# A change to a kernel

A Trainium2 kernel in raw Bass. Each change is traced through the code before it is run; then its result is given, and at the end why.

## The inputs

From the reference program:

~~~python
D_MODEL = 1024
BATCH = 1
SEQ = 512
DEPTH = 1
CHUNK = 64
D_MIX = D_MODEL
LRU_WIDTH = D_MIX // 4
LRU_HEADS = 4
LRU_HEAD_DIM = LRU_WIDTH // LRU_HEADS
CONV_WIDTH = 4
LRU_C = 8.0
FOX_WIDTH = D_MIX // 2
FOX_HEAD_DIM = 64
FOX_HEADS = FOX_WIDTH // FOX_HEAD_DIM
Q_BLOCK = 128
RWKV_WIDTH = D_MIX - LRU_WIDTH - FOX_WIDTH
RWKV_HEAD_DIM = 64
RWKV_HEADS = RWKV_WIDTH // RWKV_HEAD_DIM
DECAY_RANK = 32
AAA_RANK = 32
GATE_RANK = 64
N_GROUPS = 4
EXPERTS_PER_GROUP = 4
N_EXPERTS = N_GROUPS * EXPERTS_PER_GROUP
TOP_K = 2
D_EXPERT = 256
NORM_EPS = 1e-6
GN_EPS = 64e-5
LRU_COLS = 2 * LRU_WIDTH
FOX_COLS = 3 * FOX_WIDTH + FOX_HEADS
RWKV_COLS = 3 * RWKV_WIDTH + DECAY_RANK + AAA_RANK + GATE_RANK
D_IN = LRU_COLS + FOX_COLS + RWKV_COLS
DEPTH_2 = 2
CHUNK_2 = 128
RET_HEADS = 4
RET_QK_DIM = 128
RET_V_DIM = 256
RET_QK_WIDTH = RET_HEADS * RET_QK_DIM
RET_V_WIDTH = RET_HEADS * RET_V_DIM
GMLP_GROUPS = 4
GMLP_WIDTH = D_MODEL
GMLP_GROUP_DIM = GMLP_WIDTH // GMLP_GROUPS
def setup_inputs(seed=0):
    out = dict(first_inputs(seed))
    for name, value in second_inputs(seed + 1).items():
        if name != "x":
            out[name + "_2"] = value
    return out
def setup_inputs(seed=0):
    import zlib
    import numpy as np
    out = dict(_drawn_inputs(seed))
    spreads = {}
    factors = {'lru_ba': 8.0,
     'lru_bx': 8.0,
     'lru_norm_g': 3.165,
     'fox_qnorm_g': 3.039,
     'fox_knorm_g': 4.147,
     'fox_norm_g': 3.015,
     'rwkv_w2': 8.0,
     'rwkv_a0': 3.407,
     'rwkv_kk': 4.609,
     'rwkv_ka': 3.477,
     'rwkv_ln_g': 5.893,
     'rwkv_ln_b': 8.0,
     'norm2_g': 3.059,
     'router_gb': 3.899,
     'router_eb': 5.293,
     'b_ada_2': 3.19,
     'norm1_2': 8.0,
     'norm2_2': 6.185,
     'bs_gmlp_2': 4.513,
     'vnorm_gmlp_2': 28.388,
     'b_pool_2': 51.645,
     'pool_scale_2': 3.768,
     'final_norm_2': 7.975}
    for name, (base, spread) in spreads.items():
        noise = np.random.default_rng([zlib.crc32(name.encode()), seed]).standard_normal(out[name].shape)
        drawn = base * np.exp(spread * noise) if base else spread * noise
        out[name] = __import__('jax').numpy.asarray(drawn.astype(out[name].dtype))
    for name, factor in factors.items():
        out[name] = (out[name] * factor).astype(out[name].dtype)
    return out
~~~

## The kernel

This version passes the check below. Parts that the changes do not touch are left out, as marked.

~~~python
from contextlib import ExitStack, contextmanager
import concourse.bass as bass
import numpy as np
from concourse import mybir
F32 = mybir.dt.float32
F32R = mybir.dt.float32r
I32 = mybir.dt.int32
ALU = mybir.AluOpType
ACT = mybir.ActivationFunctionType
AX = mybir.AxisListType
P = 128
TOK = 512
TB = TOK // P
D = 1024
KT = D // P
SLAB_COLS = 256
SLAB = KT * SLAB_COLS
EPS = 1e-6
GN_EPS = 64e-5
IN1_PAIRS, OUT1_PAIRS = 6, 2
# ... lines 21 to 27 left out
LAYERS = 2
L_Q, L_K, L_V, L_G = 0, 1, 2, 4
L_VS, L_BR0, L_U, L_P, L_BR1 = 6, 8, 12, 14, 16
L_POOL, L_Y2 = 20, 22
L_WOUT, L_FF = 25, 27
# ... lines 33 to 40 left out
CH = 64
# ... lines 42 to 64 left out
INVERSE_LEVELS = 5
# ... lines 66 to 76 left out
class Steps:
    def __init__(self, eng, done):
        self.eng, self.done, self.n, self.own = eng, done, 0, 0
# ... lines 80 to 82 left out
    def __call__(self, ins, sem=None, value=None):
# ... lines 84 to 87 left out
        else:
            ins.then_inc(sem, 1)
            self.eng.wait_ge(sem, value)
    @contextmanager
    def loop(self, count, steps):
        base = self.n + self.own
        with self.eng.Fori(0, count) as i:
            self.n, self.own = base + i * steps, 0
            yield i
            assert self.own == steps, (self.own, steps)
        self.n, self.own = base + count * steps, 0
def build(nc, t):
    with ExitStack() as whole:
# ... lines 101 to 104 left out
        def sem(name):
            return whole.enter_context(nc.semaphore(name))
        lead = sb("lead", [P, 224])
        xT = sb("xT", [P, KT, TOK])
        h_hi = sb("h_hi", [P, KT, TOK], F32R)
        h_lo = sb("h_lo", [P, KT, TOK], F32R)
        raw = [sb(f"raw{j}", [P, SLAB]) for j in range(2)]
        w_hi = [sb(f"w_hi{j}", [P, SLAB], F32R) for j in range(2)]
        w_lo = [sb(f"w_lo{j}", [P, SLAB], F32R) for j in range(2)]
        T = sb("T", [P, 4, TOK])
        ident = sb("ident", [P, P])
# ... lines 116 to 120 left out
        raw_loaded = [sem(f"raw_loaded{j}") for j in range(2)]
        w_hi_ready = [sem(f"w_hi_ready{j}") for j in range(2)]
        w_lo_ready = [sem(f"w_lo_ready{j}") for j in range(2)]
        slab_done = [sem(f"slab_done{j}") for j in range(2)]
        slab_out = [sem(f"slab_out{j}") for j in range(2)]
        steps = {}
        loops_begun = sem("loops_begun")
        scalar_steps, vector_steps = sem("scalar_steps"), sem("vector_steps")
        x_loaded = [sem(f"x_loaded{n}") for n in range(4)]
        vec_loaded, out_stored = sem("vec_loaded"), sem("out_stored")
        ada_loaded = [sem(f"ada_loaded{n}") for n in range(ADA_RING)]
        ada_used, c_row_loaded, c_row_ready = sem("ada_used"), sem("c_row_loaded"), sem("c_row_ready")
# ... lines 133 to 138 stand in the diff
            return vec[rows, V1[name].start + i:V1[name].start + i + 1]
        def inner(eng, count):
            eng.sem_inc(loops_begun, 1)
            return eng.Fori(0, count)
        def split(act, m, j):
            act.wait_ge(raw_loaded[j], 16 * m + 16)
            if not isinstance(m, int) or m > 0:
                act.wait_ge(slab_done[j], m)
            act.copy(w_hi[j][:], raw[j][:]).then_inc(w_hi_ready[j], 1)
        def split_next(act, m, j):
            split(act, m + j, 1 - j)
        def remainder(pool, m, j):
# ... lines 151 to 156 stand in the diff
                pe.wait_ge(slab_out[j], m)
        def slab_rows(pe, m, j, hi, lo, ready=None):
            slab_starts(pe, m, j)
            for k in range(KT):
                if ready is not None:
                    pe.wait_ge(ready[0], ready[1] + k + 1)
                slab_piece(pe, j, k, hi, lo)
        def slab_piece(pe, j, k, hi, lo, at=None):
            for f in range(2):
                cols = slice(k * SLAB_COLS + f * P, k * SLAB_COLS + f * P + P)
                out = pd[(2 * j if at is None else at) + f][:]
                pe.matmul(out, w_hi[j][:, cols], hi[:, k], start=(k == 0), stop=False)
                pe.matmul(out, w_hi[j][:, cols], lo[:, k], start=False, stop=False)
                last = pe.matmul(out, w_lo[j][:, cols], hi[:, k], start=False, stop=(k == KT - 1))
            if k == KT - 1:
                last.then_inc(slab_done[j], 1)
# ... lines 173 to 186 left out
        def norm_squares(act, sq, parts):
            for n in parts:
                act.activation(sq[:, 2 * n:2 * n + 2], xT[:, 2 * n:2 * n + 2], ACT.Square).then_inc(norm_sq, 1)
# ... lines 190 to 193 left out
        def norm_roots(act, u):
            act.wait_ge(norm_sum, u + 1)
            act.activation(T[:, 0, 0:TB], px[0][:, 0:TB], ACT.Sqrt, bias=EPS, scale=1.0 / D).then_inc(norm_root, 1)
        def norm_hi_part(act, u, sq, shift):
            for k in range(KT):
                act.wait_ge(norm_val, 8 * u + k + 1)
# ... lines 200 to 248 left out
        def slabs_to_x_scalar(act, m, sq, u, rotated=False):
# ... lines 250 to 257 left out
            act.wait_ge(raw_loaded[1], 16 * (m + 2) + 16)
            act.wait_ge(half_done, u - 2)
# ... lines 260 to 269 stand in the diff
            for f, ready in ((0, (half_split, e + 1)), (1, (w_hi_ready[1], m + 1))):
                pool.wait_ge(*ready)
                ins = pool.tensor_tensor(by_half(w_lo[1], f), by_half(raw[1], f), by_half(w_hi[1], f).bitcast(F32),
                                         ALU.subtract)
            ins.then_inc(w_lo_ready[1], 1)
# ... lines 275 to 278 left out
        def norm_vector(dve, v, u, sq, gain, shift=None):
            spread_root(dve, u)
            for step in range(KT + 1):
                if step < KT:
                    dve.scalar_tensor_tensor(sq[:, step], xT[:, step], gain(step), px[3][:], ALU.mult,
                                             ALU.mult).then_inc(norm_val, 1)
# ... lines 285 to 296 left out
        W = over("W", w_hi[0], 0, [P, 2 * KT, TOK])
# ... lines 298 to 301 left out
        Y = sb("Y", [P, KT, TOK])
# ... lines 303 to 326 left out
        xc, lr, li, la, lb = (W[:, n:n + 2] for n in (0, 2, 4, 6, 8))
        lh = lr
        lru_sqr = W[:, 4:6]
        ln_c, ln_v = M[:, 32:34], M[:, 34:36]
# ... lines 331 to 337 stand in the diff
        probs, probsT = H[:, 12:16], M[:, 4:8]
# ... lines 339 to 352 left out
        def stage_sem(name):
            stage_sems.append(nc.alloc_semaphore(name=name))
            return stage_sems[-1]
        c_loaded = stage_sem("c_loaded")
        shifted, lora_in, lora_w, lora_a, lora_g = (stage_sem(n) for n in (
            "shifted", "lora_in", "lora_w", "lora_a", "lora_g"))
        dec_out, gate_a, gate_g = stage_sem("dec_out"), stage_sem("gate_a"), stage_sem("gate_g")
        kk_raw, kk_sq, kk_sum, kk_root = stage_sem("kk_raw"), stage_sem("kk_sq"), stage_sem("kk_sum"), stage_sem("kk_root")
        bonus_in, bonus_sum, cum_ready, prev_ready = (stage_sem(n) for n in (
            "bonus_in", "bonus_sum", "cum_ready", "prev_ready"))
        decays, scaled = stage_sem("decays"), stage_sem("scaled")
        tr_done, tr_out = stage_sem("tr_done"), stage_sem("tr_out")
        gram_done, gram_out, x0_out, x0_ready = (stage_sem(n) for n in (
            "gram_done", "gram_out", "x0_out", "x0_ready"))
        ct_ready, ct_x, ct_x_out, x_ct_x, x_next = (stage_sem(n) for n in (
            "ct_ready", "ct_x", "ct_x_out", "x_ct_x", "x_next"))
        seq_w, seq_w_out, seq_u, seq_u_out, seq_s, seq_s_out, seq_o, seq_o_out = (stage_sem(n) for n in (
            "seq_w", "seq_w_out", "seq_u", "seq_u_out", "seq_s", "seq_s_out", "seq_o", "seq_o_out"))
        ln_mean, ln_cen, ln_sq, ln_var, ln_root, y_rwkv = (stage_sem(n) for n in (
            "ln_mean", "ln_cen", "ln_sq", "ln_var", "ln_root", "y_rwkv"))
        lru_xc, lru_gates, lru_acts, lru_sqrt_in, lru_b, lru_val, lru_sq, lru_sum, lru_root, y_lru = (
            stage_sem(n) for n in ("lru_xc", "lru_gates", "lru_acts", "lru_sqrt_in", "lru_b", "lru_val",
                             "lru_sq", "lru_sum", "lru_root", "y_lru"))
        lru_gelu = stage_sem("lru_gelu")
        qk_inv, qk_spread = stage_sem("qk_inv"), stage_sem("qk_spread")
        qk_sq, qk_sum, qk_root, qk_ready, fl_soft, negc_ready = (stage_sem(n) for n in (
            "qk_sq", "qk_sum", "qk_root", "qk_ready", "fl_soft", "negc_ready"))
        sc_done, sc_max, sc_exp, sc_tr, sc_tr_out, sc_pv = (stage_sem(n) for n in (
            "sc_done", "sc_max", "sc_exp", "sc_tr", "sc_tr_out", "sc_pv"))
        fox_sq, fox_root, fox_scaled, fox_turned, y_fox, fl_in = (stage_sem(n) for n in (
            "fox_sq", "fox_root", "fox_scaled", "fox_turned", "y_fox", "fl_in"))
        qk_norm, sc_inv, o_out = (stage_sem(n) for n in ("qk_norm", "sc_inv", "o_out"))
        q_moved, qz_zero, c_row_first_loaded, c_row_first_ready = (stage_sem(n) for n in (
            "q_moved", "qz_zero", "c_row_first_loaded", "c_row_first_ready"))
# ... lines 387 to 393 stand in the diff
        turn_bank, spread_bank, out_bank = (px[1], pd[3]), (px[3], pd[0]), (px[3], pd[2])
# ... lines 395 to 399 left out
        def _(sp):
# ... lines 401 to 403 left out
            sp.dma_start(ident[:], t["ident"]).then_inc(vec_loaded, 16)
            sp.dma_start(vec[:, 0:V1_COLS], t["vec1"]).then_inc(vec_loaded, 16)
            for j in range(2):
                sp.dma_start(raw[j][:], t["slabs"][j]).then_inc(raw_loaded[j], 16)
# ... lines 408 to 414 left out
            for m in range(1, 3):
                for j in range(2):
                    sp.wait_ge(w_lo_ready[j], m)
                    sp.dma_start(raw[j][:], t["slabs"][2 * m + j]).then_inc(raw_loaded[j], 16)
# ... lines 419 to 421 left out
            with sp.Fori(3, IN1_PAIRS + 1) as m:
                for j in range(2):
                    sp.wait_ge(w_lo_ready[j], m)
                    sp.dma_start(raw[j][:], t["slabs"][bass.ds(2 * m + j, 1)]).then_inc(raw_loaded[j], 16)
# ... lines 426 to 431 left out
        def _(pool):
            pool.memset(fl[:], 0.0).then_inc(fl_in, 1)
            with pool.Fori(0, IN1_PAIRS) as m:
                for j in range(2):
                    remainder(pool, m, j)
# ... lines 437 to 442 stand in the diff
            pool.wait_ge(qz_ones, 1)
            pool.memset(H[0:1, 1:8:2], 1.0).then_inc(qz_ones, 1)
            pool.wait_ge(qz_ones, 2)
            remainder(pool, IN1_PAIRS, 0)
        @block.tensor
        def _(pe):
# ... lines 449 to 463 left out
            for n, (rows, done) in enumerate(((slice(0, 32), lora_w), (slice(32, 64), lora_a))):
# ... lines 465 to 467 left out
                last.then_inc(done, 1)
# ... lines 469 to 521 left out
            def first_product(n):
# ... lines 523 to 526 left out
                if n >= TB:
                    pe.wait_ge(x_next, n - TB + 1)
# ... lines 529 to 532 left out
            def second_products(n):
                b = n % TB
                pe.wait_ge(ct_x_out, n + 1)
                if n >= 2:
                    pe.wait_ge(x_next, n - 1)
# ... lines 538 to 559 left out
            def qk_sums(n):
                i = (n + 4) % 8
                pe.wait_ge(qk_sq, n + 1)
                pe.matmul(pd[0][0:16], halves[:, 16 - 2 * i:32 - 2 * i], sq_qk[n], start=(n == 0),
                          stop=(n == 7)).then_inc(qk_sum, 1)
            def lru_gate(n):
                name, j = ("lru_wa", "lru_wx")[n // 2], n % 2
                pe.wait_ge(lru_xc, j + 1)
                pe.matmul(gate_bank[n][:], cc(name)[:, j * P:(j + 1) * P], xc[:, j],
                          start=True, stop=True).then_inc(lru_gates, 1)
# ... lines 570 to 575 stand in the diff
                pe.matmul(spread_bank[p % 2][:], spread[:, n * P:(n + 1) * P], qk_rstd,
                          start=True, stop=True).then_inc(qk_spread, 1)
            def chunk_w(c):
                b, u = c // 2, c % 2
                rows, toks = slice(u * CH, (u + 1) * CH), slice(c * CH, (c + 1) * CH)
                pe.wait_ge(seq_s_out, c + 1)
                for j in range(2):
                    pe.matmul(seq_wu[rows, j * P:(j + 1) * P], QR[:, j, 0, toks], S_bd[c % 2][:, j * P:(j + 1) * P],
                              start=(j == 0), stop=False, skip_group_check=True)
                for h in range(HEADS):
                    last = pe.matmul(seq_wu[rows, h * CH:(h + 1) * CH], G[:, item(h, b), 256:384][:, rows],
                                     v_tok[:, b, h * CH:(h + 1) * CH], start=False, stop=(h == HEADS - 1),
                                     skip_group_check=True)
                last.then_inc(seq_w, 1)
            def out_cols(h):
                return slice((h // 2) * CH, (h // 2 + 1) * CH)
            def chunk_known(c):
                b, u = c // 2, c % 2
                rows = slice(u * CH, (u + 1) * CH)
                if c:
                    pe.wait_ge(seq_o_out, c)
                for j in range(2):
                    pe.matmul(seq_so[:, j * P:(j + 1) * P], k_tok[rows, b, j * P:(j + 1) * P],
                              v_tok[rows, b, j * P:(j + 1) * P], start=(j == 0), stop=False,
                              skip_group_check=True)
            def chunk_o(c):
                b, u = c // 2, c % 2
                rows, toks = slice(u * CH, (u + 1) * CH), slice(c * CH, (c + 1) * CH)
                pe.wait_ge(seq_s_out, c + 2)
                for j in range(2):
                    pe.matmul(seq_so[:, out_cols(2 * j)], S_bd[c % 2][:, j * P:(j + 1) * P], QR[:, j, 1, toks],
                              start=(j == 0), stop=False, skip_group_check=True)
                for h in range(HEADS):
                    pe.matmul(seq_so[64 * (h % 2):64 * (h % 2) + 64, out_cols(h)],
                              v_tok[:, b, h * CH:(h + 1) * CH], G[:, item(h, b), 384:512][:, rows],
                              start=False, stop=False, skip_group_check=True)
                for h in range(HEADS):
                    last = pe.matmul(seq_so[64 * (h % 2):64 * (h % 2) + 64, out_cols(h)],
                                     U_sb[:, h * CH:(h + 1) * CH], G[:, item(h, b), 128:256][:, rows],
                                     start=False, stop=(h == HEADS - 1), skip_group_check=True)
                last.then_inc(seq_o, 1)
            def chunk_u(c):
                b, u = c // 2, c % 2
                rows = slice(u * CH, (u + 1) * CH)
                pe.wait_ge(seq_w_out, c + 1)
                for h in range(HEADS):
                    last = pe.matmul(seq_wu[rows, 256 + h * CH:256 + (h + 1) * CH],
                                     XT[:, b, h * P:(h + 1) * P][:, rows],
                                     W_sb[:, h * CH:(h + 1) * CH], start=(h == 0), stop=(h == HEADS - 1),
                                     skip_group_check=True)
                last.then_inc(seq_u, 1)
            def chunk_s(c):
                b, u = c // 2, c % 2
                rows = slice(u * CH, (u + 1) * CH)
                pe.wait_ge(seq_u_out, c + 1)
                for j in range(2):
                    last = pe.matmul(seq_so[:, j * P:(j + 1) * P], b_tok[rows, b, j * P:(j + 1) * P],
# ... lines 633 to 666 stand in the diff
                for j in range(2):
                    pe.matmul((seq_wu, seq_so)[j][:], blk[:], OT[:, j], start=True, stop=True).then_inc(ln_mean, 1)
# ... lines 669 to 676 left out
            def lru_sums(j):
                pe.wait_ge(lru_sq, j + 1)
                for b in range(TB):
                    last = pe.matmul(seq_wu[:, b:b + 1], lru_sqr[:, j, b * P:(b + 1) * P], ones[:, 0:1],
                                     start=False, stop=(j == 1 and b == TB - 1), skip_group_check=True)
                if j == 1:
                    last.then_inc(lru_sum, 1)
# ... lines 684 to 699 left out
            def scores(n):
# ... lines 701 to 705 left out
                if n == 0:
                    pe.wait_ge(qz_ones, 2)
# ... lines 708 to 715 left out
                pe.matmul(out[:, keys - P:keys], ident[:], maskneg, start=False, stop=True).then_inc(sc_done, 1)
# ... lines 717 to 739 left out
            for n in range(len(UNITS) + 3):
# ... lines 741 to 749 left out
                if c < NCH:
                    chunk_u(c)
                    chunk_known(c)
                if n >= 3:
                    weigh(n - 3)
                if c < NCH:
                    chunk_s(c)
                if n == 6:
# ... lines 758 to 765 stand in the diff
                    spread_ln(n - 25)
# ... lines 767 to 774 left out
        def _(act):
# ... lines 776 to 857 left out
            def squares(n):
                if n < 4:
                    src = k_att[:, n]
                elif n < 6:
                    src = q_tmp[:, n - 4]
                else:
                    src = q_raw[:, n - 4]
                act.activation(sq_qk[n], src, ACT.Square).then_inc(qk_sq, 1)
            for n in range(TB * INVERSE_LEVELS):
# ... lines 867 to 869 left out
                act.copy(YS[:, n % 2], pd[n % 2][:]).then_inc(ct_x_out, 1)
# ... lines 871 to 888 left out
                if n == 5:
                    act.wait_ge(negc_ready, 1)
                    store_late(4, 0, lru_x)
                    split_next(act, 4, 1)
                if n == 10:
                    store_late(4, 1, lru_g)
                    split_next(act, 5, 0)
                if n == 15:
# ... lines 897 to 902 stand in the diff
                        act.activation(gelu[:, j], lru_g[:, j], ACT.Gelu_apprx_tanh).then_inc(lru_gelu, 1)
            act.wait_ge(x_next, TB * INVERSE_LEVELS)
            store_late(5, 1, q_raw[:, 2:4])
            for j in range(2):
                act.wait_ge(slab_out[j], IN1_PAIRS)
            def gate(n):
                dst, bias = ((lr, "lru_ba"), (li, "lru_bx"))[n // 2]
                act.wait_ge(lru_gates, n + 1)
                act.activation(dst[:, n % 2], gate_bank[n][:], ACT.Sigmoid, bias=v1(bias, n % 2)).then_inc(lru_acts, 1)
            def per_head(p):
                n = SPREADS[p]
                act.wait_ge(qk_norm, p + 1)
                if n < 4:
# ... lines 916 to 918 left out
                    act.copy(qz(2 * n + 1)[64:128], q_raw[64:128, n]).then_inc(qk_ready, 1)
                else:
                    act.copy(kz(2 * n - 7), k_att[:, n - 4]).then_inc(qk_ready, 1)
            def lb_root(j):
                act.wait_ge(lru_sqrt_in, j + 1)
                act.activation(lb[:, j], lb[:, j], ACT.Sqrt, scale=2.0).then_inc(lru_b, 1)
            def decay(j):
                act.wait_ge(lru_acts, 2)
                act.activation(la[:, j], lr[:, j], ACT.Exp, scale=small[:, 18 + j:19 + j])
                act.activation(lb[:, j], lr[:, j], ACT.Tanh, scale=small[:, 16 + j:17 + j]).then_inc(lru_b, 1)
            def chunk_out(c):
# ... lines 930 to 945 stand in the diff
            for p in range(2, 8):
                per_head(p)
            def copy_turned(n):
# ... lines 949 to 952 left out
                act.copy(probsT[:, n % 4, 0:keys], turn_bank[n % 2][:, 0:keys]).then_inc(sc_tr_out, 1)
# ... lines 954 to 967 left out
            for n in range(len(UNITS) + 4):
# ... lines 969 to 977 left out
                if BESIDE + n <= NCH:
                    chunk_out(BESIDE + n - 1)
                if n == len(UNITS):
                    act.preload_act_table(ACT.Sqrt)
                if 2 <= n < len(UNITS) + 2:
# ... lines 983 to 1001 stand in the diff
                    act.activation(small[:, 64:68], small[:, 64:68], ACT.Sqrt, bias=EPS, scale=1.0 / 256)
                    act.activation(small[:, 68:84], small[:, 68:84], ACT.Sqrt, bias=GN_EPS,
                                   scale=1.0 / CH).then_inc(ln_root, 1)
                if n == 26:
                    act.wait_ge(y_lru, 2)
                    split_next(act, IN1_PAIRS - 1, 1)
            block_roots(2, 2)
        @block.vector
        def _(dve):
# ... lines 1011 to 1103 left out
            for n in range(TB * INVERSE_LEVELS):
# ... lines 1105 to 1113 left out
                if n == 15:
                    dve.wait_ge(slab_out[0], 5)
                    dve.wait_ge(slab_done[0], IN1_PAIRS)
# ... lines 1117 to 1119 left out
            dve.memset(W_sb, 0.0)
            dve.memset(U_sb, 0.0)
# ... lines 1122 to 1130 stand in the diff
                v(dve.tensor_scalar(lb_sum[:, j], lb[:, j], 1.0, None, ALU.add))
            def lb_over(j, u):
                v(dve.reciprocal(lb_sum[:, j, half[u]], lb_sum[:, j, half[u]]))
            def lb_product(j):
                v(dve.tensor_tensor(lb[:, j], lb[:, j], lb_sum[:, j], ALU.mult), lru_sqrt_in, j + 1)
            def qk_inverse(u):
                dve.wait_ge(qk_root, 1)
                ins = dve.reciprocal(qk_rstd[:, half[u]], qk_rstd[:, half[u]])
                if u == 0:
                    v(ins)
                else:
                    v(ins, qk_inv, 1)
            def normalise(p):
                n = SPREADS[p]
                dve.wait_ge(qk_spread, p + 1)
                to, gain = (q_raw[:, n], small[:, 30:31]) if n < 4 else (k_att[:, n - 4], v1("fox_kn"))
                v(dve.scalar_tensor_tensor(to, to, gain, spread_bank[p % 2][:], ALU.mult, ALU.mult), qk_norm, p + 1)
            def lru_input(j):
                dve.wait_ge(lru_acts, 3 + j)
                v(dve.tensor_tensor(li[:, j], li[:, j], xc[:, j], ALU.mult))
# ... lines 1151 to 1158 left out
            def chunk_w_out(c):
                rows = slice((c % 2) * CH, (c % 2 + 1) * CH)
                dve.wait_ge(seq_w, c + 1)
                v(dve.tensor_copy(W_sb[rows], seq_wu[rows, 0:256]), seq_w_out, c + 1)
            def chunk_u_out(c):
                rows = slice((c % 2) * CH, (c % 2 + 1) * CH)
                dve.wait_ge(seq_u, c + 1)
                if c:
                    dve.wait_ge(seq_o, c)
                v(dve.tensor_copy(U_sb[rows], seq_wu[rows, 256:512]), seq_u_out, c + 1)
                for j in range(2):
                    last = dve.tensor_scalar(S_old[:, j * P:(j + 1) * P], S_bd[c % 2][:, j * P:(j + 1) * P],
                                             d_end[:, j, c:c + 1], None, ALU.mult)
                v(last)
            def chunk_s_out(c):
                dve.wait_ge(seq_s, c + 1)
                for j in range(2):
                    for u in range(2):
                        head, cols = slice(64 * u, 64 * u + 64), slice(j * P + 64 * u, j * P + 64 * u + 64)
                        last = dve.scalar_tensor_tensor(S_bd[(c + 1) % 2][head, cols], seq_so[head, cols],
# ... lines 1179 to 1200 stand in the diff
                  ln_cen, j + 1)
            def rwkv_out(j):
# ... lines 1203 to 1217 left out
            for n in range(len(UNITS) + 1):
# ... lines 1219 to 1232 left out
                        dve.wait_ge(o_out, p - 3)
                    v(dve.reciprocal(small[:, 40 + p % 4:41 + p % 4], small[:, 36 + p % 4:37 + p % 4]), sc_inv, p + 1)
# ... lines 1235 to 1260 stand in the diff
                    block_inverses(0, 2)
                    dve.wait_ge(ln_root, 1)
# ... lines 1263 to 1286 left out
        O = Y
# ... lines 1288 to 1387 left out
        def add_to_x(dve, v, m, j, tile, gate=None, half=None):
# ... lines 1389 to 1407 left out
        def _(sp):
# ... lines 1409 to 1474 left out
            for j in range(2):
                sp.wait_ge(w_lo_ready[j], PAIRS)
                sp.dma_start(raw[j][:], t["slabs"][2 * PAIRS + j]).then_inc(raw_loaded[j], 16)
        @block.gpsimd
        def _(pool):
# ... lines 1480 to 1486 left out
            for l in range(LAYERS):
                L = LAYERS_AT + LAYER_PAIRS * l
                remainder(pool, L, 0)
                if l:
# ... lines 1491 to 1497 stand in the diff
                remainder_halves(pool, L + L_FF, 2 * l)
                with pool.Fori(L + L_FF + 1, L + LAYER_PAIRS) as m:
                    for j in range(2):
                        remainder(pool, m, j)
            remainder(pool, PAIRS, 0)
            remainder_halves(pool, PAIRS, 2 * LAYERS - 1)
        @block.tensor
        def _(pe):
            router_w = vec[:, V1["router_w"]].rearrange("p (k n) -> p k n", k=KT)
            blocks = [slice(b * P, (b + 1) * P) for b in range(TB)]
            def logit_piece(k):
                pe.wait_ge(norm_val, KT + k + 1)
# ... lines 1510 to 1598 left out
            def gate_up(x, part):
                i = x // PER_GROUP
                hi, lo = hidden_in(i)
# ... lines 1602 to 1628 left out
            def down(x):
# ... lines 1630 to 1636 left out
                for kt in range(2):
                    hi, lo = hidT_hi[x % 2][:, kt * P:(kt + 1) * P], hidT_lo[x % 2][:, kt * P:(kt + 1) * P]
# ... lines 1639 to 1671 left out
            for f in range(KT):
                put_back(f, TB - 1).then_inc(back_done, 1)
# ... lines 1674 to 1680 stand in the diff
                    for n in range(4):
                        slab_rows(pe, L + at + n // 2, n % 2, hi, lo, ready if n == 0 else None)
                def branch(at, y_at):
                    with inner(pe, 4) as i:
                        slab_rows(pe, L + at + i, 0, h_hi, h_lo)
# ... lines 1686 to 1758 left out
                def pool_slab(n):
# ... lines 1760 to 1763 left out
                    for gi in range(2):
                        for et in range(2):
                            out = (pd if gi == 0 else px)[2 * j + et][:]
                            for kt in range(2):
                                cols = slice((2 * gi + kt) * SLAB_COLS + et * P,
# ... lines 1769 to 1771 left out
                                pe.matmul(out, w_hi[j][:, cols], y_hi[:, k], start=(kt == 0), stop=False)
                                pe.matmul(out, w_hi[j][:, cols], y_lo[:, k], start=False, stop=False)
# ... lines 1774 to 1782 stand in the diff
                slab_rows(pe, L + L_Y2 + 1, 1, y_hi, y_lo)
                for j in range(2):
                    slab_rows(pe, L + L_Y2 + 2, j, y_hi, y_lo)
                slabs_to_x(pe, L + L_WOUT, h_hi, h_lo, (y_ready, yb + Y_MG), 3 + 2 * l, O, 4 * l + 4)
# ... lines 1787 to 1802 left out
        def _(act):
            a = steps["scalar"].again(act)
            round_scalar(act, Y, 0)
            def square_pair(n):
                act.wait_ge(slab_out[n % 2], IN1_PAIRS + n // 2 + 1)
                if n == 3:
                    act.wait_ge(norm_added, 1)
                act.activation(sq_pairs[n], xT[:, 2 * n:2 * n + 2], ACT.Square).then_inc(norm_sq, 1)
# ... lines 1811 to 1847 left out
            for x in range(EXPERT_STEPS + 1):
                if x:
# ... lines 1850 to 1852 left out
                    act.copy(hidT_hi[(x - 1) % 2], px[(x - 1) % 2][:, 0:256]).then_inc(moe_hT_hi, 1)
# ... lines 1854 to 1859 left out
                if x == EXPERT_STEPS - 1:
                    act.wait_ge(moe_acc, STAIRS - 1)
                    act.wait_ge(blk_lo, STAIRS - 1)
                    for b in range(TB - 1):
                        act.copy(acc_hi[:, b * D:(b + 1) * D], acc[:, b * D:(b + 1) * D]).then_inc(y_blk_hi, 1)
# ... lines 1865 to 1879 left out
                if x % PER_GROUP in (1, 2) and i < STAIRS:
# ... lines 1881 to 1886 left out
                    act.copy(sorted_blk[i % 2][:, half], src).then_inc((blk_hi, blk_lo)[half], 1)
            act.wait_ge(moe_acc, STAIRS)
            act.copy(acc_hi[:, 3 * D:4 * D], acc[:, 3 * D:4 * D]).then_inc(y_blk_hi, 1)
            for n in range(3):
                act.wait_ge(moe_x, 2 * n + 2)
                norm_squares(act, O, [n])
# ... lines 1893 to 1895 left out
                split(act, LAYERS_AT, j)
# ... lines 1897 to 1903 stand in the diff
                act.wait_ge(lay_ready, l + 1)
                act.dma_start(pos.bitcast(I32), t["positions"].partition_broadcast(P)).then_inc(tables_loaded, 16)
                act.dma_start(MG[:, 2:4], t["decays"]).then_inc(tables_loaded, 16)
                norm_hi_part(act, 2 + 2 * l, O, lambda k: lv_(MOD + k))
# ... lines 1908 to 1934 left out
                def round_value(k, yo, vo):
                    act.wait_ge(y_val, vb + vo + k + 1)
                    act.copy(y_hi[:, k], O[:, k]).then_inc(y_hi_ready, 1)
# ... lines 1938 to 2012 left out
                m = L + L_POOL
                split_next(act, m, 0)
# ... lines 2015 to 2021 stand in the diff
                        ins = act.activation(O[:, 2 * i + f], pd[f][:], ACT.Sigmoid)
                    ins.then_inc(slab_out[0], 1)
                def pool_out(n):
# ... lines 2025 to 2032 left out
                    for k in range(4):
                        act.wait_ge(y_val, vb + VAL_POUT + 4 * n + k + 1)
                        act.copy(y_hi[:, 4 * n + k], T[:, k]).then_inc(y_hi_ready, 1)
                def round_merged(i):
                    act.wait_ge(branch_part, 8 * l + 4 + i + 1)
                    for k in (2 * i, 2 * i + 1):
                        act.copy(h_hi[:, k], MG[:, k]).then_inc(y_hi_ready, 1)
# ... lines 2040 to 2055 left out
                def up_down(q, last_group=False):
# ... lines 2057 to 2060 left out
                    if last_group:
                        slabs_to_x_scalar(act, at + 2, O, 4 + 2 * l, rotated=True)
                    else:
                        for n in range(4):
                            split(act, at + 3 + n // 2, n % 2)
                with inner(act, FF_GROUPS - 1) as q:
# ... lines 2067 to 2076 stand in the diff
            round_vector(dve, Y, 0)
            def turned_rest(k):
                dve.wait_ge(norm_hi, KT + k + 1)
                dve.tensor_tensor(ht_lo[:, :, k * P:(k + 1) * P], px[2 + k % 2][:].rearrange("p (b n) -> p b n", b=TB),
                                  ht_hi[:, :, k * P:(k + 1) * P].bitcast(F32), ALU.subtract).then_inc(h_ready, 1)
            for n in range(4):
                dve.wait_ge(x_loaded[n], 32)
                add_to_x(dve, v, IN1_PAIRS + n // 2, n % 2, 4 * (n // 2))
                for k in (2 * n, 2 * n + 1):
                    dve.tensor_scalar(MG[:, k], xT[:, k], v1("norm2", k), None, ALU.mult).then_inc(norm_val, 1)
# ... lines 2087 to 2192 left out
            for x in range(EXPERT_STEPS + 1):
                if x:
                    dve.wait_ge(moe_hT_hi, x)
                    dve.tensor_tensor(hidT_lo[(x - 1) % 2], px[(x - 1) % 2][:, 0:256],
                                      hidT_hi[(x - 1) % 2].bitcast(F32), ALU.subtract).then_inc(moe_hT_lo, 1)
# ... lines 2198 to 2206 left out
                if x == EXPERT_STEPS - 1:
                    for b in range(TB - 1):
                        dve.wait_ge(y_blk_hi, b + 1)
                        dve.tensor_tensor(acc_lo[:, b * D:(b + 1) * D], acc[:, b * D:(b + 1) * D],
                                          acc_hi[:, b * D:(b + 1) * D].bitcast(F32), ALU.subtract).then_inc(y_blk_lo, 1)
# ... lines 2212 to 2228 left out
            dve.tensor_tensor(acc_lo[:, 3 * D:4 * D], acc[:, 3 * D:4 * D], acc_hi[:, 3 * D:4 * D].bitcast(F32),
                              ALU.subtract).then_inc(y_blk_lo, 1)
            banks = [px[0], px[2], px[3], pd[0], pd[1], px[1], pd[2], pd[3]]
            for f in range(KT):
                dve.wait_ge(back_done, f + 1)
                dve.tensor_tensor(xT[:, f], banks[f][:], xT[:, f], ALU.add).then_inc(moe_x, 1)
# ... lines 2235 to 2241 stand in the diff
                dve.tensor_copy(lay[:, 0:V2_COLS], v2[:, bass.ds(l, 1)])
                v(dve.tensor_tensor(lay[:, MOD:MOD + ADA_FIRST], b_ada[:, bass.ds(ADA_COLS * l, ADA_FIRST)],
# ... lines 2244 to 2246 left out
                norm_vector(dve, v, 2 + 2 * l, O, lambda k: lv_(GAIN + k), lambda k: lv_(MOD + k))
# ... lines 2248 to 2276 left out
                def remainders(tiles, y_at, lo=y_lo, hi=y_hi, src=O):
                    for k in tiles:
                        dve.wait_ge(y_hi_ready, y_at + k + 1)
                        dve.tensor_tensor(lo[:, k], src[:, k], hi[:, k].bitcast(F32),
                                          ALU.subtract).then_inc(y_ready, 1)
# ... lines 2282 to 2437 left out
    before, upto = (same & (s < q)).astype(np.float32), (same & (s <= q)).astype(np.float32)
# ... lines 2439 to 2467 left out
LAYER_VECTOR_STEPS = 60
def lay_out(inputs):
# ... lines 2470 to 2485 left out
    for l in range(LAYERS):
# ... lines 2487 to 2490 left out
        gate = [slabs_of(w[:, 6144 + D * n:6144 + D * (n + 1)]) for n in range(3)]
# ... lines 2492 to 2567 left out
~~~

## The check

Each version is built for the chip and then run in the instruction-level simulator with its race detector on. The run must end, and the outputs must be finite and agree with the reference within bounds. A version can fail by a data race, a semaphore race, a deadlock, NaN or inf, wrong values, a read of memory that it has not written, or a refusal by the build. The simulator fills memory that was never written with NaN and refuses most reads of bytes that still belong to an earlier tile. The race detector takes semaphore waits and drains, with what follows from them, as order. Queue order serves between TensorE's matmuls and transposes, except in the row-tile case below; on another engine it does not order a compute instruction's write after an earlier compute instruction's read, whatever the distance. It also counts as data races, when nothing orders them, two engines on one PSUM bank and 32-partition quadrant, reads included; two matmuls from different row tiles of one tiling mode into one bank and quadrant; and two Pool instructions in which different Q7 cores both read or both write the same 16 partitions, the cores being counted from each operand's start partition. A wait on an engine's compute instruction covers its earlier compute instructions. Most reads of SBUF or PSUM bytes last written under another tensor's name are refused, padding included.

## Change 1, to the kernel above

~~~diff
--- before.py
+++ after.py
@@ -133,6 +133,7 @@
         norm_sq, norm_sum, norm_root = sem("norm_sq"), sem("norm_sum"), sem("norm_root")
         norm_added, norm_inv, norm_spread = sem("norm_added"), sem("norm_inv"), sem("norm_spread")
         half_done, half_out, half_sq, half_split = (sem(n) for n in ("half_done", "half_out", "half_sq", "half_split"))
+        front_hi, front_lo = sem("front_hi"), sem("front_lo")
         norm_val, norm_hi, h_ready = sem("norm_val"), sem("norm_hi"), sem("h_ready")
         y_val, y_hi_ready, y_ready = sem("y_val"), sem("y_hi_ready"), sem("y_ready")
         def v1(name, i=0, rows=slice(0, P)):
@@ -151,6 +152,23 @@
             pool.wait_ge(w_hi_ready[j], m + 1)
             pool.tensor_tensor(w_lo[j][:], raw[j][:], w_hi[j][:].bitcast(F32),
                                ALU.subtract).then_inc(w_lo_ready[j], 1)
+        FRONT = (slice(0, SLAB // 2), slice(SLAB // 2, SLAB))
+        def split_front(act, m, e):
+            act.wait_ge(raw_loaded[0], 16 * m + 16)
+            act.copy(w_hi[0][:, FRONT[0]], raw[0][:, FRONT[0]]).then_inc(front_hi, 1)
+            act.copy(w_hi[0][:, FRONT[1]], raw[0][:, FRONT[1]]).then_inc(w_hi_ready[0], 1)
+        def remainder_front(pool, m, e):
+            for u, ready, done in ((0, (front_hi, e), front_lo), (1, (w_hi_ready[0], m + 1), w_lo_ready[0])):
+                pool.wait_ge(*ready)
+                pool.tensor_tensor(w_lo[0][:, FRONT[u]], raw[0][:, FRONT[u]], w_hi[0][:, FRONT[u]].bitcast(F32),
+                                   ALU.subtract).then_inc(done, 1)
+        def slab_rows_front(pe, m, e, hi, lo):
+            pe.wait_ge(front_lo, e)
+            pe.wait_ge(slab_out[0], m)
+            for k in range(KT):
+                if k == KT // 2:
+                    pe.wait_ge(w_lo_ready[0], m + 1)
+                slab_piece(pe, 0, k, hi, lo)
         def slab_starts(pe, m, j):
             pe.wait_ge(w_lo_ready[j], m + 1)
             if not isinstance(m, int) or m > 0:
@@ -260,10 +278,11 @@
             act.copy(by_half(w_hi[1], 0), by_half(raw[1], 0)).then_inc(half_split, 1)
             act.wait_ge(half_out, u - 2)
             act.activation(sq[:, 6], xT[:, 6], ACT.Square).then_inc(half_sq, 1)
+            act.preload_act_table(ACT.Sqrt)
             act.wait_ge(slab_out[1], m + 2)
             act.activation(sq[:, 7], xT[:, 7], ACT.Square).then_inc(norm_sq, 1)
+            norm_roots(act, u)
             act.copy(by_half(w_hi[1], 1), by_half(raw[1], 1)).then_inc(w_hi_ready[1], 1)
-            norm_roots(act, u)
         def by_half(buffer, f):
             return buffer[:].rearrange("p (k f n) -> p k f n", k=KT, f=2)[:, :, f]
         def remainder_halves(pool, m, e):
@@ -331,7 +350,7 @@
         q_raw, q_tmp = H[:, 8:12], T[:, 2:4]
         v_att, k_att = xT[:, 0:4], xT[:, 4:8]
         o_tok, o_sq = [M[:, n] for n in (0, 1, 8, 9)], T[:, 2]
-        sq_qk = [W[:, n] for n in (8, 9, 10, 11, 12, 13, 14, 15)]
+        sq_qk = [W[:, n] for n in (8, 9, 10, 11, 2, 3, 12, 13)]
         qk_rstd = T[0:16, 3]
         spread = W[0:16, 10:12].rearrange("p a n -> p (a n)")
         fl_a, fl_b = M[0:8, 0], M[0:8, 1]
@@ -387,7 +406,7 @@
         ada_first_loaded = [stage_sem(f"ada_first_loaded{n}") for n in range(ADA_FIRST // 4)]
         sums_out, lru_spread, ln_spread = (stage_sem(n) for n in ("sums_out", "lru_spread", "ln_spread"))
         gate_row = [stage_sem(f"gate_row{n}") for n in range(4)]
-        qz_ones = stage_sem("qz_ones")
+        qz_ones, spread_ready = stage_sem("qz_ones"), stage_sem("spread_ready")
         UNITS = [(h, qb) for qb in (3, 2, 1, 0) for h in range(8)]
         BESIDE = 3
         SPREADS = (0, 4, 1, 5, 2, 6, 3, 7)
@@ -437,6 +456,9 @@
             pool.wait_ge(slab_done[1], IN1_PAIRS)
             pool.wait_ge(slab_out[0], IN1_PAIRS)
             pool.tensor_copy(q_raw[:, 0:2], q_tmp).then_inc(q_moved, 1)
+            pool.wait_ge(qk_sum, 4)
+            pool.tensor_copy(spread.rearrange("p (h n) -> p h n", n=CH),
+                             ident[0:16, 0:16].unsqueeze(2).to_broadcast([16, 16, CH])).then_inc(spread_ready, 1)
             pool.memset(H[:, 0:8], 0.0).then_inc(qz_zero, 1)
             pool.wait_ge(qz_zero, 1)
             pool.memset(H[64:65, 0:8:2], 1.0).then_inc(qz_ones, 1)
@@ -570,6 +592,7 @@
             def qk_spreads(p):
                 n = SPREADS[p]
                 if p == 0:
+                    pe.wait_ge(spread_ready, 1)
                     pe.wait_ge(qk_inv, 1)
                 if p >= 2:
                     pe.wait_ge(qk_norm, p - 1)
@@ -633,34 +656,36 @@
                                      U_sb[rows, j * P:(j + 1) * P], start=False, stop=(j == 1),
                                      skip_group_check=True)
                 last.then_inc(seq_s, 1)
-            for n in range(4):
+            for n in range(6):
                 qk_sums(n)
+            pe.wait_ge(x_next, TB * INVERSE_LEVELS)
+            chunk_w(0)
+            qk_sums(6)
+            qk_sums(7)
+            chunk_u(0)
+            chunk_known(0)
             lru_gate(0)
-            pe.wait_ge(x_next, TB * INVERSE_LEVELS)
-            for c in range(BESIDE):
-                chunk_w(c)
-                if c:
-                    chunk_o(c - 1)
-                if c == 0:
-                    pe.wait_ge(slab_out[1], IN1_PAIRS)
-                    lru_gate(1)
-                    lru_gate(2)
-                if c == 1:
-                    lru_gate(3)
-                if c == 2:
-                    qk_spreads(2)
-                    qk_spreads(3)
-                chunk_u(c)
-                chunk_known(c)
-                if c == 0:
-                    for n in range(4, 8):
-                        qk_sums(n)
-                else:
-                    qk_spreads(4 * c - 4)
-                    qk_spreads(4 * c - 3)
-                chunk_s(c)
-            qk_spreads(6)
-            qk_spreads(7)
+            chunk_s(0)
+            pe.wait_ge(slab_out[1], IN1_PAIRS)
+            lru_gate(1)
+            chunk_w(1)
+            chunk_o(0)
+            lru_gate(2)
+            chunk_u(1)
+            chunk_known(1)
+            lru_gate(3)
+            chunk_s(1)
+            qk_spreads(0)
+            qk_spreads(1)
+            chunk_w(2)
+            chunk_o(1)
+            qk_spreads(2)
+            chunk_u(2)
+            chunk_known(2)
+            qk_spreads(3)
+            chunk_s(2)
+            for p in range(4, 8):
+                qk_spreads(p)
             def seq_means():
                 pe.wait_ge(seq_s_out, NCH + 1)
                 pe.wait_ge(seq_o_out, NCH)
@@ -758,8 +783,8 @@
                     seq_means()
                 if n in (11, 12):
                     ln_sums(n - 11)
-                if n in (18, 19):
-                    lru_sums(n - 18)
+                if n in (13, 14):
+                    lru_sums(n - 13)
                 if n == 24:
                     spread_lru()
                 if n in (25, 26):
@@ -897,6 +922,9 @@
                     store_late(5, 0, q_tmp)
                 if 16 <= n:
                     squares(n - 16)
+                if n >= 18:
+                    act.wait_ge(slab_out[0], IN1_PAIRS)
+                    squares(n - 14)
                 if n == 17:
                     act.wait_ge(slab_out[1], IN1_PAIRS - 1)
                     for j in range(2):
@@ -930,16 +958,19 @@
                 act.wait_ge(seq_o, c + 1)
                 act.copy(OT[:, :, c * CH:(c + 1) * CH], seq_so[:, 0:2 * CH].rearrange(
                     "p (a b) -> p a b", a=2)).then_inc(seq_o_out, 1)
-            for n in range(4, 8):
+            for n in range(6, 8):
                 squares(n)
             act.preload_act_table(ACT.Sqrt)
             act.wait_ge(qk_sum, 8)
             act.wait_ge(q_moved, 1)
             act.activation(qk_rstd, pd[0][0:16], ACT.Sqrt, bias=EPS, scale=1.0 / 64).then_inc(qk_root, 1)
-            for n in range(3):
+            for n in range(2):
                 gate(n)
             chunk_out(0)
+            gate(2)
             gate(3)
+            for j in range(2):
+                decay(j)
             for p in range(2):
                 per_head(p)
             chunk_out(1)
@@ -983,19 +1014,17 @@
                     copy_turned(n - 2)
                 if n >= 4:
                     weighted_out(n - 4)
-                if n in (1, 2):
-                    decay(n - 1)
                 if n in (8, 9):
                     act.wait_ge(ln_cen, n - 7)
                     act.activation(ln_v[:, n - 8], ln_c[:, n - 8], ACT.Square).then_inc(ln_sq, 1)
-                if n == 13:
+                if n == 4:
                     lb_root(0)
                     lb_root(1)
                     act.preload_act_table(ACT.Exp)
-                if n == 17:
-                    for j in range(2):
-                        act.wait_ge(lru_val, j + 1)
-                        act.activation(lru_sqr[:, j], lh[:, j], ACT.Square).then_inc(lru_sq, 1)
+                if n in (10, 12):
+                    j = (n - 10) // 2
+                    act.wait_ge(lru_val, j + 1)
+                    act.activation(lru_sqr[:, j], lh[:, j], ACT.Square).then_inc(lru_sq, 1)
                 if n == 21:
                     block_roots(0, 2)
                     act.wait_ge(sums_out, 1)
@@ -1122,9 +1151,6 @@
             dve.memset(S_old, 0.0)
             dve.memset(S_bd[1], 0.0)
             v(dve.memset(S_bd[0], 0.0), seq_s_out, 1)
-            dve.wait_ge(qk_sum, 4)
-            v(dve.tensor_copy(spread.rearrange("p (h n) -> p h n", n=CH),
-                              ident[0:16, 0:16].unsqueeze(2).to_broadcast([16, 16, CH])))
             half = [slice(0, TOK // 2), slice(TOK // 2, TOK)]
             def lb_one(j):
                 dve.wait_ge(lru_b, j + 1)
@@ -1179,22 +1205,25 @@
                                                         d_end[head, j, c:c + 1], S_old[head, cols],
                                                         ALU.mult, ALU.add)
                 v(last, seq_s_out, c + 2)
-            for c in range(BESIDE):
-                chunk_w_out(c)
-                if c == 1:
-                    qk_inverse(1)
-                if c == 2:
-                    normalise(2)
-                    normalise(3)
-                chunk_u_out(c)
-                if c >= 1:
-                    normalise(4 * c - 4)
-                    normalise(4 * c - 3)
-                chunk_s_out(c)
-                if c == 0:
-                    qk_inverse(0)
-            normalise(6)
-            normalise(7)
+            chunk_w_out(0)
+            qk_inverse(0)
+            chunk_u_out(0)
+            qk_inverse(1)
+            chunk_s_out(0)
+            chunk_w_out(1)
+            chunk_u_out(1)
+            chunk_s_out(1)
+            normalise(0)
+            normalise(1)
+            chunk_w_out(2)
+            normalise(2)
+            chunk_u_out(2)
+            normalise(3)
+            chunk_s_out(2)
+            for p in range(4, 8):
+                normalise(p)
+            lb_one(0)
+            lb_one(1)
             def ln_centre(j):
                 dve.wait_ge(ln_mean, j + 1)
                 v(dve.scalar_tensor_tensor(ln_c[:, j], (seq_wu, seq_so)[j][:], -1.0 / CH, OT[:, j], ALU.mult, ALU.add),
@@ -1235,26 +1264,25 @@
                 if c < NCH:
                     chunk_u_out(c)
                     chunk_s_out(c)
-                if n in (5, 6):
-                    lb_one(n - 5)
+                if n < 4:
+                    lb_over(n // 2, n % 2)
+                if n in (1, 3):
+                    lb_product(n // 2)
+                if n in (4, 5):
+                    lru_input(n - 4)
                 if n in (6, 7):
                     ln_centre(n - 6)
-                if 7 <= n < 11:
-                    lb_over((n - 7) // 2, (n - 7) % 2)
-                if n in (11, 12):
-                    lb_product(n - 11)
-                if n in (12, 13):
-                    lru_input(n - 12)
-                if n == 14:
+                if n == 8:
                     lru_scale(0)
                     lru_scan(0)
-                if n == 15:
+                if n == 9:
                     lru_times(0)
                     lru_scale(1)
-                if n == 16:
+                if n == 10:
                     lru_scan(1)
+                if n == 11:
                     lru_times(1)
-                if n == 20:
+                if n == 15:
                     dve.wait_ge(lru_sum, 1)
                     v(dve.tensor_copy(small[:, 64:84], seq_wu[:, 0:20]), sums_out, 1)
                 if n == 22:
@@ -1491,7 +1519,13 @@
                     remainder_halves(pool, L, 2 * l - 1)
                 else:
                     remainder(pool, L, 1)
-                with pool.Fori(L + 1, L + L_FF) as m:
+                with pool.Fori(L + 1, L + L_POOL + 1) as m:
+                    for j in range(2):
+                        remainder(pool, m, j)
+                for n in (1, 2):
+                    remainder_front(pool, L + L_POOL + n, 2 * l + n)
+                    remainder(pool, L + L_POOL + n, 1)
+                with pool.Fori(L + L_POOL + 3, L + L_FF) as m:
                     for j in range(2):
                         remainder(pool, m, j)
                 remainder(pool, L + L_FF, 0)
@@ -1674,7 +1708,7 @@
             pe.wait_ge(moe_x, 1)
             norm_tensor(pe, 2, O)
             spread_inverse(pe, 2)
-            with pe.Fori(0, LAYERS) as l:
+            for l in range(LAYERS):
                 L = LAYERS_AT + LAYER_PAIRS * l
                 yb = Y_LAYERS + Y_PER_LAYER * l
                 def rows(at, hi, lo, ready=None):
@@ -1774,9 +1808,12 @@
                                 last = pe.matmul(out, w_lo[j][:, cols], y_hi[:, k], start=False, stop=(kt == 1))
                     last.then_inc(slab_done[j], 1)
                 for n in range(2):
-                    slab_rows(pe, L + L_POOL + n, 0, h_hi, h_lo)
+                    if n:
+                        slab_rows_front(pe, L + L_POOL + n, 2 * l + 1, h_hi, h_lo)
+                    else:
+                        slab_rows(pe, L + L_POOL + n, 0, h_hi, h_lo)
                     pool_slab(n)
-                slab_rows(pe, L + L_Y2, 0, h_hi, h_lo)
+                slab_rows_front(pe, L + L_Y2, 2 * l + 2, h_hi, h_lo)
                 pe.wait_ge(y_ready, yb + Y_POUT + KT)
                 slab_rows(pe, L + L_Y2, 1, y_hi, y_lo)
                 slab_rows(pe, L + L_Y2 + 1, 0, h_hi, h_lo)
@@ -1897,7 +1934,7 @@
             act.wait_ge(moe_x, KT)
             norm_squares(act, O, [3])
             norm_roots(act, 2)
-            with a.loop(LAYERS, TB) as l:
+            for l in range(LAYERS):
                 L = LAYERS_AT + LAYER_PAIRS * l
                 yb = Y_LAYERS + Y_PER_LAYER * l
                 vb = VAL_LAYERS + VAL_PER_LAYER * l
@@ -2015,7 +2052,10 @@
                 round_scalar(act, O, yb + Y_PIN)
                 def late_gate(i):
                     act.wait_ge(slab_done[0], m + i + 1)
-                    split_next(act, m + i, 1)
+                    if i < 2:
+                        split_front(act, m + i + 1, 2 * l + i + 1)
+                    else:
+                        split_next(act, m + i, 1)
                     if i < 2:
                         act.wait_ge(y_ready, yb + Y_PIN + 2 * i + 2)
                     for f in range(2):
@@ -2067,10 +2107,10 @@
                     up_down(q)
                 up_down(FF_GROUPS - 1, True)
             u = 2 + 2 * LAYERS
-            for i in range(2):
-                act.wait_ge(norm_val, 8 * u + 4 * i + 4)
-                act.dma_start(t["out"][:, 4 * i:4 * i + 4], O[:, 4 * i:4 * i + 4]).then_inc(out_stored, 16)
-            act.wait_ge(out_stored, 32)
+            for i in range(4):
+                act.wait_ge(norm_val, 8 * u + 2 * i + 2)
+                act.dma_start(t["out"][:, 2 * i:2 * i + 2], O[:, 2 * i:2 * i + 2]).then_inc(out_stored, 16)
+            act.wait_ge(out_stored, 64)
         @block.vector
         def _(dve):
             v = steps["vector"].again(dve)
@@ -2235,7 +2275,7 @@
             dve.wait_ge(stage2_loaded, 32)
             dve.wait_ge(moe_x, KT)
             sgn = v1("sign")
-            with v.loop(LAYERS, LAYER_VECTOR_STEPS) as l:
+            for l in range(LAYERS):
                 L = LAYERS_AT + LAYER_PAIRS * l
                 yb = Y_LAYERS + Y_PER_LAYER * l
                 vb = VAL_LAYERS + VAL_PER_LAYER * l
~~~

### Trace

1. The diff, in order.
   - Adds semaphores `front_hi`, `front_lo` and helpers `split_front`, `remainder_front`, `slab_rows_front` on raw[0], w_hi[0], w_lo[0].
   - Moves `norm_roots` ahead of the last half copy in the scalar slab tail.
   - `sq_qk` slots 4 to 7 move from W 12..15 to W 2, 3, 12, 13.
   - New `spread_ready`; the fill of `spread` moves from Vector to Pool.
   - `qk_spreads(0)` waits `spread_ready`.
   - PE order of `qk_sums`, `lru_gate`, chunks 0 to 2 and `qk_spreads` is rewritten.
   - `lru_sums` moves from n = 18, 19 to 13, 14.
   - ACT squares 4 and 5 move into the inverse loop; gates, `decay`, `lb_root` and LRU squares move earlier.
   - Vector chunk order and LRU steps move earlier.
   - Layer loops become Python loops on PE, ACT and Vector; Pool splits its loop; front slabs are used at L_POOL+1 and L_Y2.
   - The output is stored in four pieces, waiting for 64.

2. Front slabs: does the count agree? `late_gate(i)` for i = 0, 1 calls `split_front(act, m + i + 1, 2 * l + i + 1)`, so e = 1, 2 for layer 0 and 3, 4 for layer 1. Pool uses `2 * l + n` for n = 1, 2, and PE uses `2l + 1` and `2l + 2`. Each increments its front semaphore once, so the values match. Is the overwrite of w_hi[0] guarded? `late_gate` first waits `slab_done[0]` for m+i+1, the preceding slab. PE then waits `front_lo` for k 0..3 (columns 0..1023, FRONT[0]) and `w_lo_ready[0]` at k = 4. Pool's overwrite of w_lo[0] follows `front_hi`, which follows that `slab_done`. This closes.

3. `norm_roots` earlier: it waits `norm_sum` u+1, which depends on `norm_sq`, incremented by the preceding activation. PE's sums need the squares and not the half slab on the printed lines. The PE lines for that tail are left out; no printed line gives a cycle.

4. `spread` on Pool: W[0:16, 10:12] overlaps `sq_qk` 2 and 3 (W 10, 11). Pool waits `qk_sum` 4, so sums 0..3 have finished reading. Its operands are SBUF and start at partition 0, core 0's own 16 partitions. PE waits `spread_ready` before its first read. The next Pool memset writes H, not W. This closes, provided sum 3 itself was fed properly; step 6 takes that up.

5. New `sq_qk` slots W 2, 3 lie in `lr`. Could `gate(0)` overwrite W 2 before PE reads it? `lru_gate(0)` follows `qk_sums(4)` and `(5)` on PE, and the gate waits `lru_gates`, which covers earlier TensorE instructions. W 8, 9 become `lb`, which `decay` now writes sooner; ACT has waited `qk_sum` 8 by then. `qk_rstd` overwrites T[0:16, 3], read by squares(5) as `q_tmp`; `qk_sum` 8 implies that square completed, and `q_moved` covers Pool. These close.

6. Does the count in `qk_sq` still name the right square? PE has `pe.wait_ge(qk_sq, n + 1)` and then reads `sq_qk[n]`, which assumes squares are issued in index order. The ACT loop runs n to 19 with
   `if 16 <= n: squares(n - 16)` and then `if n >= 18: ... squares(n - 14)`.
   By hand:
   - n = 16: squares(0), `qk_sq` 1.
   - n = 17: squares(1), 2.
   - n = 18: squares(2), 3; then squares(4), 4.
   - n = 19: squares(3), 5; then squares(5), 6.
   - after the loop: squares(6), squares(7), 7 and 8.
   On PE, `qk_sums(3)` waits for 4. That value is reached when squares(4) finishes in trip 18. It reads `sq_qk[3]` = W 11, written by squares(3) in trip 19, the fifth increment. `qk_sums(4)` waits 5 and reads W 2, written by the fourth increment: covered. `qk_sums(5)` waits 6: right. So only sum 3 is short by one.

7. Does another wait order squares(3) before `qk_sums(3)`? The PE block opens with `for n in range(6): qk_sums(n)`; the wait on `x_next` 20 comes after it, and Vector signals that one anyway. The last inverse product waits `ct_x_out` 20, incremented by `act.copy(YS[:, n % 2], ...)`, which stands before squares(3) in trip 19, so it covers nothing after it. Waits of sums 0, 1, 2 ask for 1, 2, 3. Any later ACT signal (`qk_sq` 5, `slab_out[1]` from `store_late(5, 1, ...)`) is not waited for before that matmul. Lines of the PE inverse loop are left out, but ACT increments nothing between squares(3) and squares(5) that they could use on the printed lines. The old order squares(0..3) in trips 16..19 gave `qk_sq` 4 to squares(3); the insertion broke it. The read of W 11 and its write are unordered.

8. What would show in the run? After copy 19, ACT issues squares(3) at once, while PE must finish the trip-19 products and three full-width sums before sum 3. The value probably lands in time, so wrong numbers or a refused read of bytes last written as w_lo[0] is only possible; the missing order holds on every schedule. Pool's wait of `qk_sum` 4 does not cure it: it follows the reader.

9. LRU moves: ACT `lb_root` at n = 4 needs Vector's `lb_product(1)` at n = 3; ACT squares at 10 and 12 need `lru_times` at 9 and 11; PE `lru_sums` at 13, 14 need those; Vector's copy at 15 needs `lru_sum`. Each consumer comes later in trip number, so no cycle appears. `lru_sums` with start=False still follows `ln_sums` at 11, 12 in the same bank. `lb_sum`'s place is left out.

10. PE chunk order: chunk_u(0) waits `seq_w_out` 1, given by Vector before `qk_inverse(0)`, whose `qk_root` needs sums 6, 7, issued before chunk_u(0). No cycle. `qk_spreads` stay in order 0..7 with their `qk_norm` waits. The gates after index 0 still follow the `slab_out[1]` wait.

11. Output: four 16-increments make 64, matching the wait; each piece waits `norm_val` 8u+2i+2. This closes.

12. Weighing: the firm fault is `qk_sums(3)` reading W 11 under a count that squares(4) satisfies, with nothing else ordering squares(3) before it. Stale or wrong values depend on timing; the missing order does not. A data race is the forecast.

Verdict before the run: it fails with a data race (chance of passing: 4 in 100).

### Result

The version failed with a data race.

~~~text
RaceCondition: Single-core race (core 0)
READ(sb_W_50) without proper synchronization with prior op WRITE(sb_W_50) which is Activation instruction #114, but this READ is only synchronized with Activation instructions through #113.
Prior Instruction I-2338 : ACT Activation out=[dt.float32@sb_W_50_set+5632:[[8192, 128], [1, 512]]] in=[dt.float32@sb_xT_set+3584:[[4096, 128], [1, 512]], 0, 1, 0] func=ActivationFunctionType.Square  update:S[qk_sq]++1
Current Instruction I-1363 :  PE Matmult wait:S[qk_sq]>=4 out=[dt.float32@pd0_set:[[512, 16], [1, 512]]] in=[dt.float32@sb_W_50_set+5632:[[8192, 128], [1, 512]], dt.float32@sb_c1_set+2306:[[2336, 128], [1, 16]]] start_tensor_calc=False stop_tensor_calc=False tile_size=(128, 32) tile_position=(0, 0)  update:S[qk_sum]++1
~~~

## Trying a fix

Steps 6 and 7 found it: PE I-1363 waits `qk_sq` 4, covering Activation through #113, while I-2338, `squares(3)` into W 11 (offset 5632), is #114. A repair must issue squares in index order; one ACT reorder restores every `qk_sums` count.

~~~diff
--- before.py
+++ after.py
@@ -923,7 +923,8 @@
                 if 16 <= n:
                     squares(n - 16)
-                if n >= 18:
+                if n == 19:
                     act.wait_ge(slab_out[0], IN1_PAIRS)
-                    squares(n - 14)
+                    squares(4)
+                    squares(5)
                 if n == 17:
                     act.wait_ge(slab_out[1], IN1_PAIRS - 1)
~~~

The squares now come in the order 0 to 7, so `qk_sq` n + 1 names `squares(n)` for every sum, and `qk_sum` 4 again covers the writes under `spread`. The increment total stays 8, and squares 4 and 5 stay inside the inverse loop. No new wait enters. What remains is a second fault behind this one: the earlier `lb_sum` use, the left-out lines of the gate banks, or the layer loops' step counts. Chance of passing: 77 in 100.

The patched version passed the check.

The code gives the order 0 to 7, and the run shows that the check passes with it; the patched version was not run on a chip. The patch cures the fault and gives up only trip 18 for square 4. "waits `qk_sq` 4, covering Activation through #113" is false: count 4 reaches squares(4), and trip 19's `act.copy` follows it. "must issue squares in index order" is too strong: sum 3 waiting for 5 would also do.

## Why change 1 failed

The deciding rule comes from the code: `qk_sums(n)` waits for a count that equals its index plus one, so a count names a square only while squares are issued in index order. Before the change the trips issued them so, and count 4 covered `squares(3)`; the wait for `ct_x_out` 20 covers only the squares issued before trip 19's copy. On a chip the read is equally unordered, since the Trainium skill's overview says engines synchronise only through semaphores; stale W 11 is possible, but whether it occurs is not run.

The trace in hindsight. The forecast was right. Step 6 decided it by listing which square makes each increment, and step 7 by looking for another wait and finding none; both hold. Step 1 is wrong that the gates move earlier: on ACT `gate(2)` moves behind `chunk_out(0)` and no gate moves ahead, and on PE `lru_gate(0)` moves behind `chunk_u(0)`. The passing run of the patched version bears out steps 3, 9 and 10 for the simulator: the moved `norm_roots`, the earlier LRU steps and the new chunk order build and run there. Step 3 rested on PE lines left out, step 7 partly on the left-out inverse loop, and step 9 left the place of `lb_sum` open. Step 8's estimate that the value probably lands in time is a guess that no run shows. The trace named no second fault, and none showed.

To carry over. When a change alters the order of calls that increment one semaphore, write out their issue order and check that each count a consumer waits for is reached only after the slot it reads is written, or that another wait orders that write before the read.
